# A change to a kernel

A Trainium2 kernel in raw Bass. Each change is traced through the code before it is run; then its result is given, and at the end why.

## The inputs

From the reference program:

~~~python
D_MODEL = 1024
BATCH = 1
SEQ = 256
DEPTH = 1
N_BRANCH = 4
BRANCH_W = D_MODEL // 2
DN_HEADS = 4
DN_DK = BRANCH_W // DN_HEADS
DN_DV = BRANCH_W // DN_HEADS
DN_CHUNK = 64
CONV_W = 4
GM_GROUPS = 4
GM_CH = BRANCH_W // GM_GROUPS
GM_CHUNK = 128
SW_HEADS = 8
SW_KV_HEADS = 2
SW_HD = BRANCH_W // SW_HEADS
SW_WINDOW = 128
SW_BLOCK = 128
MEM_LEN = 256
XM_HEADS = 4
XM_HD = BRANCH_W // XM_HEADS
EPS = 1e-6
NEG_INF = -1e30
IN_SPLITS = [
    3 * BRANCH_W,
    BRANCH_W,
    DN_HEADS,
    DN_HEADS,
    2 * BRANCH_W,
    BRANCH_W,
    SW_HEADS * SW_HD,
    SW_KV_HEADS * SW_HD,
    SW_KV_HEADS * SW_HD,
    BRANCH_W,
    XM_HEADS * XM_HD,
    BRANCH_W,
    N_BRANCH * D_MODEL,
]
D_IN = sum(IN_SPLITS)
DEPTH_2 = 2
N_MIXERS = 2
RMS_EPS = 1e-6
FFN_HIDDEN = 2816
Q_BLOCK = 128
NEG = -1e30
MLA_HEADS = 16
MLA_Q_LORA = 384
MLA_KV_LORA = 256
MLA_NOPE = 64
MLA_ROPE = 32
MLA_V = 64
ROPE_THETA = 10000.0
NSA_HEADS = 16
NSA_GROUPS = 4
NSA_QK = 64
NSA_V = 64
def setup_inputs(seed=0):
    out = dict(first_inputs(seed))
    for name, value in second_inputs(seed + 1).items():
        if name != "x":
            out[name + "_2"] = value
    return out
def setup_inputs(seed=0):
    import zlib
    import numpy as np
    out = dict(_drawn_inputs(seed))
    spreads = {}
    factors = {'norm_mem': 5.956,
     'sinks': 6.086,
     'ffn_norm_a_2': 8.0,
     'mix_norm_2': 8.0,
     'ffn_norm_b_2': 8.0,
     'final_norm_2': 32.648,
     'mla_q_norm_2': 8.0,
     'mla_kv_norm_2': 8.0,
     'nsa_cmp_pos_k_2': 22.44,
     'nsa_cmp_pos_v_2': 30.912,
     'rel_bias_2': 4.884}
    for name, (base, spread) in spreads.items():
        noise = np.random.default_rng([zlib.crc32(name.encode()), seed]).standard_normal(out[name].shape)
        drawn = base * np.exp(spread * noise) if base else spread * noise
        out[name] = __import__('jax').numpy.asarray(drawn.astype(out[name].dtype))
    for name, factor in factors.items():
        out[name] = (out[name] * factor).astype(out[name].dtype)
    return out
~~~

## The kernel

This version passes the check below. Parts that the changes do not touch are left out, as marked.

~~~python
import numpy as np
from contextlib import ExitStack
import concourse.bass as bass
from concourse import mybir
F32 = mybir.dt.float32
F32R = mybir.dt.float32r
ALU = mybir.AluOpType
ACT = mybir.ActivationFunctionType
AX = mybir.AxisListType
P = 128
S = 256
TT = S // P
D = 1024
KC = D // P
TW = 2048
CW = TW // KC
SLOTS = 3
EPS = 1e-6
# ... lines 19 to 22 left out
NBR = 4
DN_H = 4
SW_H, SW_KV, SW_D, SW_WIN = 8, 2, 64, 128
XM_H = 4
MLA_H, MLA_QL, MLA_KVL, MLA_N, MLA_R, MLA_V = 16, 384, 256, 64, 32, 64
# ... lines 28 to 30 left out
NCMP = (S - CMP_L) // CMP_ST + 1
BUCKETS = 32
PAIRS = TT * DN_H
def plan():
# ... lines 35 to 37 left out
    t += ["gmv0", "gmv1", "gmu0", "gmu1", "gmz0", "gmz1"]
    t += ["ba"] + [f"dn{j}" for j in range(6)] + ["dnz0", "dnz1"]
    for n in range(NBR):
        for half in range(2):
# ... lines 42 to 48 stand in the diff
    t += [f"nsao{j}" for j in range(4)]
    t += ffn_names(3)
    return t + ["pad"]
def ffn_names(f):
# ... lines 53 to 56 left out
PLAN = plan()
USED = {"ba": KC * P, "ng": KC * P, "uq0": 1536, "uq1": 1536, "uq2": 1536, "uq3": 1536}
TILE = {n: i for i, n in enumerate(PLAN)}
NT = len(PLAN)
PLAIN = [n for n in PLAN if n[0] not in "fu" and n[:4] != "gate" and n != "pad"]
UNIT = {n: i for i, n in enumerate(PLAIN)}
# ... lines 63 to 170 left out
    last = np.concatenate([win_m[:, 512:640], np.zeros((D, 64), np.float32), rope, rope[:, 16:],
                           rope[:, :16]], axis=1)
# ... lines 173 to 177 left out
    kv = wukv.reshape(MLA_KVL, MLA_H, 2, 64)
# ... lines 179 to 213 left out
def build(nc, A, out):
    ctx = ExitStack()
    with ctx:
# ... lines 217 to 224 left out
        xs = sb("xs", [P, TT, D])
        nt = sb("nt", [P, 2, KC, S], F32R)
        nth, ntl = nt[:, 0], nt[:, 1]
# ... lines 228 to 231 left out
        SCR = 14336
        with nc.sbuf_tensor("scr_a", [P, 2048], F32), nc.sbuf_tensor("nt_y", [P, 2, KC, S], F32R) as nt_y, \
                nc.sbuf_tensor("scr_b", [P, 3072], F32), nc.sbuf_tensor("nt_m", [P, 2, KC, S], F32R) as nt_m:
            pass
        scr = sb("scr", [P, SCR])
        with nc.sbuf_tensor("yth", [P, NBR, 4, S], F32R) as yth, \
                nc.sbuf_tensor("ytl", [P, NBR, 4, S], F32R) as ytl:
# ... lines 239 to 241 left out
        late = sb("late", [P, 7168])
        ps = [ctx.enter_context(nc.psum_tensor(f"ps{i}", [P, 512], F32)) for i in range(4)]
# ... lines 244 to 247 left out
        def carve(memory, sizes, base=0):
            got, at = {}, base
            for name, size in sizes:
                got[name] = memory[:, at:at + size]
                at += size
            assert at <= memory.shape[1], (at, sizes)
            return got
        def c_(name, w):
            return con[:, CON[name]:CON[name] + w]
        ident, upto, before, ones = (c_(n, P) for n in ("ident", "upto", "before", "ones"))
        causal, window = c_("causal", 256), c_("window", 256)
        used_small = [0]
        def tiny(w):
            used_small[0] += w
            assert used_small[0] <= 1000
            return small[:, used_small[0] - w:used_small[0]]
        def r3(ap, a):
            return ap.rearrange("p (a b) -> p a b", a=a)
        def vcol(name, c):
            return vec[:, VEC[name] + c:VEC[name] + c + 1]
# ... lines 268 to 270 left out
        at_s = [at_buf["s"][:, 0:512], at_buf["s"][:, 512:1024], xs[:, 0, 0:512]]
# ... lines 272 to 274 left out
        gm = carve(scr, [("u", 1024), ("z", 1024), ("v", 1024), ("w", 512), ("wt", 512), ("sq", 1024)], 2048)
        dn = carve(scr, [("cin", 3108), ("cact", 3072), ("tok", 3072), ("kb", 1024), ("rw", 512),
                         ("kt", 1024), ("qt", 1024), ("qgt", 512), ("kd", 512)])
# ... lines 278 to 284 stand in the diff
        ns["kw"] = scr[:, ns_xk_at:ns_xk_at + 2048]
        nl = carve(late, [("w1", 4096), ("y", 2048), ("vc", 1024)])
        nt_ = carve(late, [("hot", 512), ("tbl", 16), ("line", 512)], 4096)
        sems = {}
        def s_(name):
            if name not in sems:
                sems[name] = ctx.enter_context(nc.semaphore(name))
            return sems[name]
        raw_here = [s_(f"raw_here{i}") for i in range(SLOTS)]
        w_high, w_low, w_used = s_("w_high"), s_("w_low"), s_("w_used")
        bank_done = [s_("bank_done0"), s_("bank_done1")]
# ... lines 296 to 299 left out
        def split_high(act, t, i=None):
            act.wait_ge(raw_here[t % SLOTS], val(16 * (t // SLOTS + 1), by(i, 16)))
            if t >= SLOTS:
                act.wait_ge(w_used, val(t - SLOTS + 1, by(i, SLOTS)))
            n = TW if i is not None else USED.get(PLAN[t], TW)
            nc.scalar.activation(high[t % SLOTS][:, 0:n], raw[t % SLOTS][:, 0:n], ACT.Copy).then_inc(w_high, 1)
        def split_low(dve, t, i=None):
            dve.wait_ge(w_high, val(t + 1, by(i, SLOTS)))
            n = TW if i is not None else USED.get(PLAN[t], TW)
            nc.vector.tensor_tensor(low[t % SLOTS][:, 0:n], raw[t % SLOTS][:, 0:n],
                                    high[t % SLOTS][:, 0:n].bitcast(F32), ALU.subtract).then_inc(w_low, 1)
        def plain_free(name):
            return UNIT[name] // 2
        def bank_of(name):
            return 4 + UNIT[name] % 2
        class Chain:
            def __init__(self, eng, name):
                self.eng, self.sem, self.n = eng, s_(name), 0
            def mark(self, ins):
                ins.then_inc(self.sem, 1)
                self.n += 1
            def link(self, ins):
                self.mark(ins)
                self.eng.wait_ge(self.sem, self.n)
            def join(self):
                self.eng.wait_ge(self.sem, self.n)
        as3 = lambda ap, n: ap.rearrange("p (t c) -> p t c", t=n)
        NTM, NTY = (nt_m[:, 0], nt_m[:, 1]), (nt_y[:, 0], nt_y[:, 1])
        TURNS = {
            "mem": (xs, 8, "mem", nth, ntl), "pre": (xs, 8, "pre", nth, ntl),
# ... lines 330 to 337 stand in the diff
        }
        turn_at, n_ = {}, 0
        for name, spec in TURNS.items():
            turn_at[name] = n_
            n_ += (spec[1] + 1) // 2
        turned, turn_high, turn_low = s_("turned"), s_("turn_high"), s_("turn_low")
# ... lines 344 to 346 left out
        def pe_turn(pe, name, waits={}):
            src = TURNS[name][0]
            for b, count, chunks in turn_banks(name):
                if b in waits:
                    pe.wait_ge(*waits[b])
                for c in chunks:
                    for t in range(TT):
                        at = 256 * (c - 2 * b) + P * t
                        last = nc.tensor.transpose(ps[b][:, at:at + P], src[:, t, P * c:P * c + P], ident)
                last.then_inc(turned, 1)
        def act_turn(act, name):
            _, _, gain, high_, _ = TURNS[name]
            for b, count, chunks in turn_banks(name):
                act.wait_ge(turned, count)
                if gain is None:
                    n = len(chunks)
                    last = nc.scalar.activation(high_[:, 2 * b:2 * b + n, :], r3(ps[b][:, 0:256 * n], n), ACT.Copy)
                else:
                    for c in chunks:
                        at = 256 * (c - 2 * b)
                        last = nc.scalar.activation(high_[:, c, :], ps[b][:, at:at + 256], ACT.Copy,
                                                    scale=vcol(gain, c))
                last.then_inc(turn_high, 1)
        def dve_turn(dve, name):
            _, _, gain, high_, low_ = TURNS[name]
            for b, count, chunks in turn_banks(name):
                dve.wait_ge(turn_high, count)
                if gain is None:
                    n = len(chunks)
                    last = nc.vector.tensor_tensor(low_[:, 2 * b:2 * b + n, :], r3(ps[b][:, 0:256 * n], n),
                                                   high_[:, 2 * b:2 * b + n, :].bitcast(F32), ALU.subtract)
                else:
                    for c in chunks:
                        at = 256 * (c - 2 * b)
                        last = nc.vector.scalar_tensor_tensor(
                            out=low_[:, c, :], in0=ps[b][:, at:at + 256], scalar=vcol(gain, c),
                            in1=high_[:, c, :].bitcast(F32), op0=ALU.mult, op1=ALU.subtract)
                last.then_inc(turn_low, 1)
        def turn_done(name):
            return turn_at[name] + len(turn_banks(name))
# ... lines 387 to 390 left out
        PARTS = 4
        def updated(name, part=PARTS - 1):
            return PARTS * UPDATES.index(name) + part + 1
# ... lines 394 to 401 stand in the diff
        norm_rs = {n: tiny(TT) for n in NORMS}
        half_rs = {n: tiny(TT) for n in LATE}
        power = tiny(16)
# ... lines 405 to 409 left out
        def act_norm(act, name):
            src = norm_src.get(name, x)
            for t in range(TT):
                if name == "mem":
                    act.wait_ge(mem_here[t], 16)
                if name == "pre":
                    act.wait_ge(x_here, 16)
                if name in NORM_OF:
                    act.wait_ge(x_ready, updated(NORM_OF[name], 2 + t if by_rows(name) else PARTS - 1))
                nc.scalar.activation(xs[:, t, :], src[:, t, :], ACT.Square,
                                     accum_out=norm_ss[name][:, t:t + 1]).then_inc(norm_sum, 1)
# ... lines 421 to 429 left out
        def root_here(eng, name, t=TT - 1):
            eng.wait_ge(norm_root, TT * NORMS.index(name) + t + 1)
        def dve_norm(dve, name, gain=None):
            src = norm_src.get(name, x)
            for t in range(TT):
                root_here(dve, name, t)
                root = norm_rs[name][:, t:t + 1]
                if gain is None:
                    ins = nc.vector.tensor_scalar(xs[:, t, :], src[:, t, :], root, None, ALU.mult)
                else:
                    ins = nc.vector.scalar_tensor_tensor(out=xs[:, t, :], in0=src[:, t, :], scalar=root, in1=gain,
                                                         op0=ALU.mult, op1=ALU.mult)
                ins.then_inc(norm_scaled, 1)
        def pe_norm(pe, name):
            n = SCALED.index(name)
            for t in range(TT):
                pe.wait_ge(norm_scaled, TT * n + t + 1)
                for b, _, chunks in turn_banks(name):
                    for c in chunks:
                        at = 256 * (c - 2 * b) + P * t
# ... lines 450 to 456 stand in the diff
        root_row = scr[:, SCR - 256:SCR]
        def late_bank(name, c):
            bank = ps[((6, 7, 0, 2) if by_rows(name) else (0, 1, 2, 3))[c // 2]]
            return bank[:, S * (c % 2):S * (c % 2) + S]
        def late_at(name, chunk):
            return KC * LATE.index(name) + chunk + 1
        def pair_at(name, chunk):
            return PARTS * LATE.index(name) + chunk // 2 + 1
        def pe_late_turn(pe, name, t, chunks, part):
            pe.wait_ge(x_ready, updated(NORM_OF[name], part))
            for c in chunks:
                ins = nc.tensor.transpose(late_bank(name, c)[:, P * t:P * t + P], x[:, t, P * c:P * c + P], ident)
                if t == TT - 1 and c % 2:
                    ins.then_inc(late_turned, 1)
# ... lines 471 to 473 left out
        def act_late_turn(act, name, chunks):
            for c in chunks:
                if c % 2 == 0:
                    act.wait_ge(late_turned, pair_at(name, c))
                ins = nc.scalar.activation(nth[:, c, :], late_bank(name, c), ACT.Copy, scale=vcol(LATE_GAIN[name], c))
                if c % 2:
                    ins.then_inc(late_high, 1)
        def dve_late_turn(dve, name, chunks):
            for c in chunks:
                dve.wait_ge(late_high, pair_at(name, c))
                nc.vector.scalar_tensor_tensor(out=ntl[:, c, :], in0=late_bank(name, c), scalar=vcol(LATE_GAIN[name], c),
                                               in1=nth[:, c, :].bitcast(F32), op0=ALU.mult,
# ... lines 486 to 492 stand in the diff
            nc.gpsimd.tensor_scalar(half_rs[name], norm_rs[name], 0.5, 1.0, ALU.mult, ALU.mult)
            for t in range(TT):
# ... lines 495 to 512 stand in the diff
            nc.tensor.matmul(out_, stat[0], mov[1], start=False, stop=False, skip_group_check=True)
            return nc.tensor.matmul(out_, stat[1], mov[0], start=False, stop=last, skip_group_check=True)
        def slot(t, k, w):
            return [h[t % SLOTS][:, 0:k * w].rearrange("p (k w) -> p k w", k=k) for h in (high, low)]
        def weights_here(pe, t, i=None):
            pe.wait_ge(w_low, val(t + 1, by(i, SLOTS)))
        def turned_chunk(pe, name, k):
# ... lines 520 to 522 left out
            elif name is not None and k % 2 == 0:
                pe.wait_ge(turn_low, turn_at[name] + k // 2 + 1)
        def by_feature(out_, wt, col, act_, ks, k0=0, pe=None, after=None):
            for k in range(ks):
                turned_chunk(pe, after, k)
                last = split_product(out_, [w[:, k, col:col + P] for w in wt],
                                     [a[:, k0 + k, :] for a in act_], k == 0, k == ks - 1)
            return last
# ... lines 531 to 538 left out
        def by_token(out_, wt, col, n, act_, ks, t, k0=0, pe=None, after=None):
            for k in range(ks):
                turned_chunk(pe, after, k)
                last = split_product(out_, [a[:, k0 + k, P * t:P * t + P] for a in act_],
                                     [w[:, k, col:col + n] for w in wt], k == 0, k == ks - 1)
            return last
        NT_ = (nth, ntl)
        def pe_plain(pe, name, kind, after=None, acts=NT_):
            t, out_ = TILE[name], ps[bank_of(name)]
            weights_here(pe, t)
            if UNIT[name] >= 2:
                pe.wait_ge(bank_done[UNIT[name] % 2], plain_free(name))
            if kind == "F":
                for j in range(2):
                    last = by_feature(out_[:, S * j:S * j + S], slot(t, KC, CW), P * j, acts, KC, 0, pe,
                                      None if j else after)
            elif kind == "T":
                for j in range(TT):
                    last = by_token(out_[:, CW * j:CW * j + CW], slot(t, KC, CW), 0, CW, acts, KC, j, 0, pe,
                                    None if j else after)
            elif kind == "FT":
                by_feature(out_[:, 0:S], slot(t, KC, CW), 0, NT_, KC)
                for j in range(TT):
                    last = by_token(out_[:, S + P * j:S + P * j + P], slot(t, KC, CW), P, P, NT_, KC, j)
            elif kind == "TF":
                for j in range(TT):
                    by_token(out_[:, P * j:P * j + P], slot(t, KC, CW), 0, P, NT_, KC, j, 0, pe,
                             None if j else after)
                last = by_feature(out_[:, S:2 * S], slot(t, KC, CW), P, NT_, KC)
            else:
                last = by_feature(out_[:, 0:S], slot(t, KC, P), 0, NT_, KC)
            last.then_inc(w_used, 1)
        def pe_half(pe, name, kind, j):
            t, out_ = TILE[name], ps[bank_of(name)]
            if j == 0:
                weights_here(pe, t)
                pe.wait_ge(bank_done[UNIT[name] % 2], plain_free(name))
            if kind == "F":
                last = by_feature(out_[:, S * j:S * j + S], slot(t, KC, CW), P * j, NT_, KC)
            else:
# ... lines 579 to 584 stand in the diff
        def bank_read(name, ins):
            ins.then_inc(bank_done[UNIT[name] % 2], 1)
        def wait_bank(eng, name):
            eng.wait_ge(bank_done[UNIT[name] % 2], UNIT[name] // 2 + 1)
# ... lines 589 to 595 left out
        for h in range(SW_H):
            kv = h // (SW_H // SW_KV)
            UNITS.append(dict(q=sw["q"][:, S * (h // 2):S * (h // 2) + S], k=padded(sw["k"], kv, h % 2),
                              v=[r3(sw["v"], TT)[:, t, 64 * kv:64 * kv + 64] for t in range(TT)],
                              d=64, causal=True, mask=window, scale=SW_D ** -0.5))
# ... lines 601 to 613 stand in the diff
        at_scored, at_max, at_exp, at_turned, at_out, at_read = (
            s_(n) for n in ("at_scored", "at_max", "at_exp", "at_turned", "at_out", "at_read"))
        at_copied = [s_("at_copied0"), s_("at_copied1")]
        RING = 6
        at_mx, at_nm, at_sum, at_inv, at_sinkexp = ([tiny(TT) for _ in range(RING)] for _ in range(5))
# ... lines 619 to 627 left out
        def pe_y(pe, name, c):
            src, b = TURNS[name][0], c // 2
            if c == 4:
                pe.wait_ge(turn_low, y_turned(name, 0))
# ... lines 632 to 717 left out
        def copy_probs(eng, a):
# ... lines 719 to 724 left out
            else:
                ins = nc.scalar.activation(at_p[1][:, 0:w], ps[3][:, 0:w], ACT.Copy)
            ins.then_inc(at_copied[a % 2], 1)
        def act_units(act, first, n, lead, sinks=False, y=None):
            for a in range(first, first + n + 2):
# ... lines 730 to 733 left out
                if a < first + n:
# ... lines 735 to 739 left out
                        act.wait_ge(at_read, a - RING + 1)
                    src = at_s[b] if u["causal"] else ps[a % 2]
                    if sinks:
                        nc.scalar.activation(at_sinkexp[r], at_nm[r], ACT.Exp,
# ... lines 744 to 750 stand in the diff
                if y and off == 0 and b >= 0:
                    act_y(act, y, b)
            if y:
                act_y(act, y, 3)
        def dve_units(dve, ch, first, n, evac, lead, sinks=False, y=None):
            for a in range(first, first + n + 4):
                if a == first + 2:
                    lead()
                if a < first + n:
# ... lines 760 to 769 left out
                    else:
                        for t in (1, 0):
                            ch.mark(nc.vector.tensor_reduce(at_mx[r][:, t:t + 1], ps[a % 2][:, cols_of(u, t)],
                                                            AX.X, ALU.max))
                    ch.join()
# ... lines 775 to 780 stand in the diff
                if first <= a - 4:
                    b, r = a % 2, (a - 4) % RING
                    dve.wait_ge(at_exp, a - 3)
                    if sinks:
# ... lines 785 to 795 left out
        def rep(ap, n):
            return ap.unsqueeze(1).broadcast_to([ap.shape[0], n, ap.shape[1]])
# ... lines 798 to 801 left out
        def act_step(act, name):
            if TILE[name] + 2 < NT:
                split_high(act, TILE[name] + 2)
        def dve_step(dve, name):
            if TILE[name] + 2 < NT:
                split_low(dve, TILE[name] + 2)
# ... lines 808 to 832 left out
        pair = lambda ap, n: ap[:, P * n:P * n + P]
# ... lines 834 to 872 left out
        QUARTERS = [(tt, half) for half in range(2) for tt in range(TT)]
        def pe_ffn(pe, f, follow=None):
# ... lines 875 to 973 left out
        def act_ffn(act, f, follow=None):
# ... lines 975 to 1034 left out
        def dve_ffn(dve, f, follow=None):
# ... lines 1036 to 1156 left out
        def merge_split_low(dve, t, i):
            dve.wait_ge(w_high, val(t + 1, by(i, 6)))
            nc.vector.tensor_tensor(low[t % SLOTS][:], raw[t % SLOTS][:], high[t % SLOTS][:].bitcast(F32),
                                    ALU.subtract).then_inc(w_low, 1)
        def dve_merge_branch(dve, n, i=None):
            for half in range(2):
# ... lines 1163 to 1167 left out
                dve.wait_ge(w_used, val(t + 3, by(i, 6)))
                for b in range(2):
# ... lines 1170 to 1175 left out
                        .then_inc(mg_mul, 1)
                    dve.wait_ge(mg_mul, val(q + 1, by(i, 4)))
                    if n == 0 and i is None:
                        ins = nc.vector.tensor_copy(mg["m"][:, c], mg["prod"][:, c])
# ... lines 1180 to 1196 stand in the diff
        (ns_w1, ns_tbl, ns_line, ns_linec, ns_lined, ns_bias, ns_hid, ns_hc, ns_kc, ns_kcd, ns_vc,
         ns_vcd, ns_cs, ns_cm, ns_ce, ns_posed, ns_ct, ns_ctc, ns_co, ns_cy, ns_zero, ns_pos, ns_pos0, ns_gt) = (
            s_("ns_" + n) for n in ("w1", "tbl", "line", "linec", "lined", "bias", "hid", "hc", "kc",
                                    "kcd", "vc", "vcd", "cs", "cm", "ce", "posed", "ct", "ctc", "co", "cy", "zero",
# ... lines 1201 to 1251 left out
        def _(pool):
# ... lines 1253 to 1262 left out
            nc.gpsimd.tensor_scalar(gm_ms, gm_ss, 1.0 / BW, EPS, ALU.mult, ALU.add).then_inc(gm_mean, 1)
            pool.wait_ge(gm_mean, 1)
            nc.gpsimd.tensor_tensor(gm_rs, gm_ms, power[:, 0:TT], ALU.pow).then_inc(gm_root, 1)
# ... lines 1266 to 1268 left out
            nc.gpsimd.tensor_scalar(d_ms, d_ss, 1.0, EPS, ALU.mult, ALU.add).then_inc(dn_mean, 1)
            pool.wait_ge(dn_mean, 1)
            nc.gpsimd.tensor_tensor(d_rs, d_ms, power, ALU.pow).then_inc(dn_root, 1)
            pool.wait_ge(dn_osum, 1)
            nc.gpsimd.tensor_scalar(d_om, d_os, 1.0 / P, EPS, ALU.mult, ALU.add).then_inc(dn_omean, 1)
            pool.wait_ge(dn_omean, 1)
            nc.gpsimd.tensor_tensor(d_or, d_om, power[:, 0:PAIRS], ALU.pow).then_inc(dn_oroot, 1)
            pool.wait_ge(turn_low, turn_done("ya"))
            pool.dma_start(mg["post"], A["post"]).then_inc(mg_post, 16)
            pool.wait_ge(norm_sum, TT * (NORMS.index("post") + 1))
            nc.gpsimd.tensor_scalar(norm_ms["post"], norm_ss["post"], 1.0 / D, EPS, ALU.mult, ALU.add)\
                .then_inc(norm_mean, TT)
            pool.wait_ge(norm_mean, TT * (NORMS.index("post") + 1))
# ... lines 1282 to 1293 stand in the diff
            pool.dma_start(w2s[:, :, :], A["w2"]).then_inc(ns_w1, 16)
            pool.dma_start(poss[:, :, :], A["pos"]).then_inc(ns_w1, 16)
            pool.dma_start(nt_["hot"][0:BIAS_ROWS, :], A["hot"]).then_inc(ns_tbl, 16)
            pool.dma_start(nt_["tbl"][0:BIAS_ROWS, :], A["bucket_bias"]).then_inc(ns_tbl, 16)
            nc.gpsimd.memset(ns["ks"], 0.0).then_inc(zeroed, 1)
# ... lines 1299 to 1321 left out
        def _(act):
# ... lines 1323 to 1431 left out
            nc.scalar.activation(d_wt, ps[2][:, :], ACT.Copy).then_inc(dn_wc, 1)
            act.wait_ge(dn_o0, 2)
            nc.scalar.activation(d_S, ps[6][:, :], ACT.Copy).then_inc(dn_sc, 1)
# ... lines 1435 to 1443 left out
            for j in range(4):
# ... lines 1445 to 1447 left out
                for t in range(TT):
                    last = nc.scalar.activation(xs[:, t, CW * j:CW * j + CW], o[:, t, :], ACT.Square,
                                                accum_out=post_ss[:, 4 * t + j:4 * t + j + 1])
# ... lines 1451 to 1482 stand in the diff
                nc.scalar.activation(mk_[0:64, 4 * b:4 * b + 4:2, :], r3(ps[4 + b][0:64, :], 2), ACT.Copy)\
                    .then_inc(ml_ka, 1)
            act.wait_ge(ml_v, 1)
            nc.scalar.activation(as3(ml["v"], TT)[:, 0, 0:512], ps[2][:, :], ACT.Copy).then_inc(ml_va, 1)
            def act_v():
                act_step(act, "uv")
                act.wait_ge(ml_v, 3)
                nc.scalar.activation(as3(ml["v"], TT)[:, 1, 0:512], ps[4][:, :], ACT.Copy).then_inc(ml_va, 1)
# ... lines 1491 to 1528 left out
        def _(dve):
# ... lines 1530 to 1596 left out
            nc.vector.tensor_tensor(gm["sq"], gm["sq"], gm["u"], ALU.mult).then_inc(gm_y, 1)
            dve.wait_ge(gm_high, 1)
            nc.vector.tensor_tensor(ytl[:, 1], r3(gm["sq"], 4), yth[:, 1].bitcast(F32), ALU.subtract)\
# ... lines 1600 to 1664 left out
            nc.vector.tensor_tensor(r3(dn["kd"], 4), tok[:, 0, 4:8, :], bc(d_ekd[:, 0:4], P), ALU.mult)
# ... lines 1666 to 1743 left out
            for j in range(4):
# ... lines 1745 to 1747 left out
                if j == 3:
                    nc.vector.tensor_reduce(norm_ss["post"], r3(post_ss, TT), AX.X, ALU.add).then_inc(norm_sum, TT)
# ... lines 1750 to 1755 left out
            for j in range(PARTS):
                c = slice(CW * j, CW * j + CW)
                for t in range(TT):
                    last = nc.vector.scalar_tensor_tensor(out=x[:, t, c], in0=as3(mg["o"], TT)[:, t, c],
                                                          scalar=norm_rs["post"][:, t:t + 1], in1=x[:, t, c],
                                                          op0=ALU.mult, op1=ALU.add)
                last.then_inc(x_ready, 1)
# ... lines 1763 to 1787 stand in the diff
                    uq_here(dve, j, b)
                    if j + b:
# ... lines 1790 to 1795 stand in the diff
                nc.vector.tensor_copy(mk_[0:64, 4 * b + 1:4 * b + 4:2, :], r3(ps[4 + b][64:128, :], 2))\
                    .then_inc(ml_kd, 1)
            dve.wait_ge(ml_v, 2)
            nc.vector.tensor_copy(as3(ml["v"], TT)[:, 0, 512:1024], ps[3][:, :]).then_inc(ml_vd, 1)
            def dve_v():
                dve_step(dve, "uv")
                dve.wait_ge(w_used, TILE["uv"] + 1)
                nc.vector.tensor_copy(as3(ml["v"], TT)[:, 1, 512:1024], ps[5][:, :]).then_inc(ml_vd, 1)
# ... lines 1804 to 1908 left out
        def _(pe):
# ... lines 1910 to 2032 left out
                last = nc.tensor.matmul(pair(ps[6], h), pair(dn["kd"], h), pair(d_u, h), start=True, stop=True)
# ... lines 2034 to 2040 left out
            for h in range(DN_H):
                nc.tensor.matmul(pair(ps[0], h), pair(dn["qgt"], h), pair(d_S, h), start=True, stop=False,
                                 skip_group_check=True)
                last = nc.tensor.matmul(pair(ps[0], h), pair(d_A, 4 + h), pair(d_vn, h), start=False, stop=True,
                                        skip_group_check=True)
# ... lines 2046 to 2051 left out
            pe.wait_ge(turn_low, turn_done("ya"))
# ... lines 2053 to 2057 left out
                    pe_merge_gates(pe, 1, half, i)
                    pe_merge_up(pe, 1, half, i)
            pe.wait_ge(mg_sig, 4 * NBR)
            for j in range(4):
# ... lines 2062 to 2104 stand in the diff
                pe.wait_ge(ml_va, 1)
                pe.wait_ge(ml_vd, 1)
            def v_here():
                pe.wait_ge(ml_va, 2)
                pe.wait_ge(ml_vd, 2)
# ... lines 2110 to 2196 left out
~~~

## The check

Each version is built for the chip and then run in the instruction-level simulator with its race detector on. The run must end, and the outputs must be finite and agree with the reference within bounds. A version can fail by a data race, a semaphore race, a deadlock, NaN or inf, wrong values, a read of memory that it has not written, or a refusal by the build. The simulator fills memory that was never written with NaN and refuses most reads of bytes that still belong to an earlier tile.

## Change 1, to the kernel above

~~~diff
--- before.py
+++ after.py
@@ -42,7 +42,7 @@
             t += [f"gate{n}{half}0", f"gate{n}{half}1", f"up{n}{half}"]
     t += [f"out{j}" for j in range(4)]
     t += ffn_names(0)
-    t += ["mlain2", "mlain0", "mlain1"] + [f"uq{j}" for j in range(4)] + ["uk", "uv"]
+    t += ["mlain0", "mlain1", "mlain2"] + [f"uq{j}" for j in range(4)] + ["uk", "uv"]
     t += [f"mlao{j}" for j in range(4)]
     t += ffn_names(1) + ffn_names(2)
     t += ["nkc", "nvc", "nq0", "ng", "nq1", "nq2", "nq3", "nks", "nvs", "nkw", "nvw"]
@@ -278,7 +278,11 @@
         mg = carve(scr, [("sg", 2048), ("prod", 2048), ("m", 2048), ("o", 2048), ("post", 1024)])
         ff = carve(scr, [("sg", 512), ("h", 512), ("g", 512), ("u", 512)])
         ml = carve(scr, [("buf", 2048), ("q", 4096), ("k", 4096), ("v", 2048), ("y", 2048)])
-        mlc = carve(late, [("c", 1280), ("rot", 512), ("kr", 512)])
+        mlc = carve(late, [("rot", 512), ("kr", 512)], 1280)
+        mls = carve(late, [("kv", 512), ("kvn", 512), ("diag", 512)], 4352)
+        mlb = carve(scr, [("sq", 1280), ("rows", 512)])
+        ch_ = yth.rearrange("p n k s -> p (n k) s")[:, 4:9]
+        cl_ = ytl.rearrange("p n k s -> p (n k) s")[:, 0:5]
         ns = carve(scr, [("buf", 2048), ("q", 2048), ("ks", 2048), ("vs", 512), ("vw", 512), ("xk", 1280),
                          ("xv", 1280), ("bias", 4096)])
         ns_xk_at = 2048 + 2048 + 2048 + 512 + 512
@@ -330,8 +334,6 @@
             "ym": (as3(xm["y"], TT), 4, None, yth[:, 3], ytl[:, 3]),
             "yc": (as3(sw["y"], TT), 4, None, yth[:, 2], ytl[:, 2]),
             "ya": (as3(dn["kt"], TT), 4, None, yth[:, 0], ytl[:, 0]),
-            "mx0": (xs, 8, "mx0", nth, ntl),
-            "mlc": (as3(mlc["c"], TT), 5, "qn", nth, ntl),
             "mly": (as3(ml["y"], TT), 8, None) + NTY,
             "mx1": (xs, 8, "mx1", nth, ntl),
             "nsy": (as3(nl["y"], TT), 8, None) + NTY,
@@ -394,8 +396,9 @@
         def by_rows(name):
             return NORM_OF[name].startswith("ffn")
         NORMS = ["mem", "pre", "post", "f0", "mx0", "f1", "f2", "mx1", "f3", "final"]
-        SCALED = ["mem", "pre", "mx0", "mx1", "final"]
-        LATE = ["f0", "f1", "f2", "f3"]
+        SCALED = ["mem", "pre", "mx1", "final"]
+        LATE = ["f0", "mx0", "f1", "f2", "f3"]
+        SPREAD = ["f0", "f1", "f2", "f3"]
         norm_src = {"mem": scr[:, 0:TT * D].rearrange("p (t c) -> p t c", t=TT)}
         norm_ss = {n: tiny(TT) for n in NORMS}
         norm_ms = {n: tiny(TT) for n in NORMS}
@@ -450,7 +453,7 @@
                         last = nc.tensor.transpose(ps[b][:, at:at + P], xs[:, t, P * c:P * c + P], ident)
                     if t == TT - 1:
                         last.then_inc(turned, 1)
-        LATE_GAIN = {"f0": "fa0", "f1": "fb0", "f2": "fa1", "f3": "fb1"}
+        LATE_GAIN = {"f0": "fa0", "mx0": "mx0", "f1": "fb0", "f2": "fa1", "f3": "fb1"}
         late_turned, late_high, late_low, late_diag, late_spread, late_root = (
             s_("late_" + n) for n in ("turned", "high", "low", "diag", "spread", "root"))
         diag = scr[:, SCR - 512:SCR - 256].rearrange("p (t c) -> p t c", t=TT)
@@ -486,7 +489,7 @@
                                                op1=ALU.subtract).then_inc(late_low, 1)
         def pool_late_root(pool, name):
             pool_norm(pool, name)
-            n = LATE.index(name)
+            n = SPREAD.index(name)
             root_here(pool, name)
             if n:
                 pool.wait_ge(late_spread, n)
@@ -495,18 +498,18 @@
                 nc.gpsimd.tensor_scalar(diag[:, t, :], ident, norm_rs[name][:, t:t + 1], 1.0, ALU.mult, ALU.mult)\
                     .then_inc(late_diag, 1)
         def pe_late_root(pe, name):
-            n = LATE.index(name)
+            n = SPREAD.index(name)
             pe.wait_ge(late_diag, TT * (n + 1))
             pe.wait_ge(late_low, late_at(name, KC - 1))
             for t in range(TT):
                 last = nc.tensor.matmul(ps[0][:, P * t:P * t + P], ones, diag[:, t, :], start=True, stop=True)
             last.then_inc(late_spread, 1)
         def act_late_root(act, name):
-            n = LATE.index(name)
+            n = SPREAD.index(name)
             act.wait_ge(late_spread, n + 1)
             nc.scalar.activation(root_row[:, :], ps[0][:, 0:S], ACT.Copy).then_inc(late_root, 1)
         def root_row_here(eng, name):
-            eng.wait_ge(late_root, LATE.index(name) + 1)
+            eng.wait_ge(late_root, SPREAD.index(name) + 1)
         root_two = root_row[:, :].unsqueeze(1).broadcast_to([P, 2, S])
         def split_product(out_, stat, mov, first, last):
             nc.tensor.matmul(out_, stat[0], mov[0], start=first, stop=False, skip_group_check=True)
@@ -579,6 +582,32 @@
                 last = by_token(out_[:, CW * j:CW * j + CW], slot(t, KC, CW), 0, CW, NT_, KC, j)
             if j:
                 last.then_inc(w_used, 1)
+        def pe_first_feature(pe, name, norm):
+            t, out_ = TILE[name], ps[bank_of(name)]
+            w = slot(t, KC, CW)
+            weights_here(pe, t)
+            pe.wait_ge(bank_done[UNIT[name] % 2], plain_free(name))
+            def with_high(j, ks):
+                for k in ks:
+                    pe.wait_ge(late_high, pair_at(norm, k))
+                    for h in range(2):
+                        nc.tensor.matmul(out_[:, S * j:S * j + S], w[1 - h][:, k, P * j:P * j + P], nth[:, k, :],
+                                         start=j + k + h == 0, stop=False, skip_group_check=True)
+            def with_low(j, ks):
+                for k in ks:
+                    pe.wait_ge(late_low, late_at(norm, k))
+                    last = nc.tensor.matmul(out_[:, S * j:S * j + S], w[0][:, k, P * j:P * j + P], ntl[:, k, :],
+                                            start=False, stop=k == KC - 1, skip_group_check=True)
+                return last
+            with_high(0, range(4))
+            pe_late_turn(pe, norm, 1, range(4, KC), 3)
+            with_high(1, range(4))
+            with_low(0, range(4))
+            with_low(1, range(4))
+            with_high(0, range(4, KC))
+            with_high(1, range(4, KC))
+            with_low(0, range(4, KC))
+            with_low(1, range(4, KC)).then_inc(w_used, 1)
         def read_bank(eng, name):
             eng.wait_ge(w_used, TILE[name] + 1)
             return ps[bank_of(name)]
@@ -601,13 +630,14 @@
         for h in range(MLA_H):
             UNITS.append(dict(q=r3(ml["q"], MLA_H)[0:96, h, :], k=r3(ml["k"], MLA_H)[0:96, h, :],
                               v=[r3(ml["v"], TT)[:, t, 64 * h:64 * h + 64] for t in range(TT)],
-                              d=64, causal=True, mask=causal, scale=(MLA_N + MLA_R) ** -0.5))
+                              d=64, causal=True, mask=causal, scale=None))
         for kk, vv in (("ks", "vs"), ("kw", "vw")):
             for h in range(NSA_H):
                 g = h // NSA_R
                 UNITS.append(dict(q=ns["q"][:, S * (h // 2):S * (h // 2) + S], k=padded(ns[kk], g, h % 2),
                                   v=[r3(ns[vv], TT)[:, t, 64 * g:64 * g + 64] for t in range(TT)],
                                   d=64, causal=True, mask=r3(ns["bias"], NSA_H)[:, h, ::-1], scale=NSA_D ** -0.5))
+        q_scale, q_negscale = tiny(TT), tiny(TT)
         XM0, SW0 = 0, XM_H
         MLA0 = SW0 + SW_H
         NSA0 = MLA0 + MLA_H
@@ -744,7 +774,8 @@
                                              bias=row[:, ROW["sink"] + a - first:ROW["sink"] + a - first + 1])
                     for t in (1, 0):
                         c = cols_of(u, t)
-                        last = nc.scalar.activation(at_s[b][:, c], src[:, c], ACT.Exp, scale=u["scale"],
+                        scale = q_scale[:, t:t + 1] if u["scale"] is None else u["scale"]
+                        last = nc.scalar.activation(at_s[b][:, c], src[:, c], ACT.Exp, scale=scale,
                                                     bias=at_nm[r][:, t:t + 1], accum_out=at_sum[r][:, t:t + 1])
                     last.then_inc(at_exp, 1)
                 b, off = divmod(a - (first + n - 2 * KC) - 9, 4)
@@ -775,6 +806,8 @@
                     if sinks:
                         ins = nc.vector.tensor_scalar(at_nm[r], at_mx[r], -u["scale"],
                                                       neg_sink[:, a - first:a - first + 1], ALU.mult, ALU.min)
+                    elif u["scale"] is None:
+                        ins = nc.vector.tensor_tensor(at_nm[r], at_mx[r], q_negscale, ALU.mult)
                     else:
                         ins = nc.vector.tensor_scalar(at_nm[r], at_mx[r], -u["scale"], None, ALU.mult)
                     ins.then_inc(at_max, 1)
@@ -1180,17 +1213,19 @@
                     else:
                         ins = nc.vector.tensor_tensor(mg["m"][:, c], mg["m"][:, c], mg["prod"][:, c], ALU.add)
                     ins.then_inc(mg_add, 1)
-        (ml_ss, ml_ms, ml_rs, ml_cs, ml_q, ml_qa, ml_qd, ml_ka, ml_kd, ml_va, ml_vd, ml_krd, ml_v) = (
-            s_("ml_" + n) for n in ("ss", "ms", "rs", "cs", "q", "qa", "qd", "ka", "kd", "va",
-                                    "vd", "krd", "v"))
+        (ml_chigh, ml_sum, ml_ms, ml_rs, ml_diag, ml_spread, ml_rows, ml_kvm, ml_kvhigh, ml_kvlow, ml_kr,
+         ml_krd, ml_q, ml_qa, ml_qd, ml_ka, ml_kd, ml_va, ml_vd, ml_v) = (
+            s_("ml_" + n) for n in ("chigh", "sum", "ms", "rs", "diag", "spread", "rows", "kvm", "kvhigh",
+                                    "kvlow", "kr", "krd", "q", "qa", "qd", "ka", "kd", "va", "vd", "v"))
         def uq_here(eng, j, b):
             if b:
                 eng.wait_ge(w_used, TILE[f"uq{j}"] + 1)
             else:
                 eng.wait_ge(ml_q, j + 1)
-        m_ss, m_ms, m_rs = tiny(4), tiny(4), tiny(4)
-        mc = as3(mlc["c"], TT)
-        MLC = [(t, c) for c in (slice(0, MLA_QL), slice(MLA_QL, MLA_QL + MLA_KVL)) for t in range(TT)]
+        m_e, m_ms, m_rs = tiny(TT), tiny(4), tiny(4)
+        m_sq, m_kv, m_kvn = r3(mlb["sq"], 5), r3(mls["kv"], 2), r3(mls["kvn"], 2)
+        m_diag, m_rows = r3(mls["diag"], 4), mlb["rows"]
+        MLA_SCALE = (MLA_N + MLA_R) ** -0.5
         mq, mk_ = r3(ml["q"], MLA_H), r3(ml["k"], MLA_H)
         mrot = mlc["rot"]
         rope_ = c_("rope", S)
@@ -1282,12 +1317,14 @@
             nc.gpsimd.tensor_tensor(norm_rs["post"], norm_ms["post"], power[:, 0:TT], ALU.pow).then_inc(norm_root, TT)
             pool_late_root(pool, "f0")
             pool_norm(pool, "mx0")
-            for n, w in enumerate((MLA_QL, MLA_KVL)):
-                c = slice(TT * n, TT * n + TT)
-                pool.wait_ge(ml_ss, TT * n + TT)
-                nc.gpsimd.tensor_scalar(m_ms[:, c], m_ss[:, c], 1.0 / w, EPS, ALU.mult, ALU.add).then_inc(ml_ms, 1)
-                pool.wait_ge(ml_ms, n + 1)
-                nc.gpsimd.tensor_tensor(m_rs[:, c], m_ms[:, c], power[:, 0:TT], ALU.pow).then_inc(ml_rs, 1)
+            pool.wait_ge(ml_ms, 2)
+            nc.gpsimd.tensor_tensor(m_rs, m_ms, power[:, 0:4], ALU.pow).then_inc(ml_rs, 1)
+            pool.wait_ge(ml_rs, 1)
+            for n, root in enumerate([norm_rs["mx0"][:, t:t + 1] for t in range(TT)]
+                                     + [m_rs[:, TT + t:TT + t + 1] for t in range(TT)]):
+                nc.gpsimd.tensor_scalar(m_diag[:, n, :], ident, root, 1.0, ALU.mult, ALU.mult).then_inc(ml_diag, 1)
+            pool.wait_ge(ml_kr, 1)
+            pool.dma_start(mk_[64:96, :, :], rep(mlc["kr"][64:96, S:2 * S], MLA_H)).then_inc(ml_krd, 16)
             pool_late_root(pool, "f1")
             pool.wait_ge(x_ready, updated("mla"))
             pool.dma_start(nl["w1"], A["w1"].rearrange("p m w -> p (m w)")).then_inc(ns_w1, 16)
@@ -1451,32 +1488,33 @@
                 last.then_inc(post_squared, 1)
             act_late_turn(act, "f0", range(KC))
             act_norm(act, "f0")
-            act_ffn(act, 0)
-            act_norm(act, "mx0")
-            act_turn(act, "mx0")
-            act_step(act, "mlain2")
-            for j in range(2):
+            act_ffn(act, 0, "mx0")
+            for j in range(3):
                 name = f"mlain{j}"
                 act_step(act, name)
-                bank_read(name, nc.scalar.activation(mc[:, :, CW * j:CW * j + CW], r3(read_bank(act, name), TT),
-                                                     ACT.Copy))
-            wait_bank(act, "mlain0")
-            wait_bank(act, "mlain1")
-            wait_bank(act, "mlain2")
-            for n, (t, c) in enumerate(MLC):
-                w = c.stop - c.start
-                nc.scalar.activation(xs[:, 0, 0:w] if n % 2 else xs[:, 1, 0:w], mc[:, t, c], ACT.Square,
-                                     accum_out=m_ss[:, n:n + 1]).then_inc(ml_ss, 1)
-                if n == 1:
-                    act.wait_ge(ml_ss, 2)
-            act_turn(act, "mlc")
+                bank = read_bank(act, name)
+                for c in (2 * j, 2 * j + 1):
+                    src = bank[:, S * (c % 2):S * (c % 2) + S]
+                    if c < 3:
+                        nc.scalar.activation(ch_[:, c, :], src, ACT.Copy, scale=vcol("qn", c))
+                    elif c < 5:
+                        nc.scalar.activation(m_kv[:, c - 3, :], src, ACT.Copy, scale=vcol("kvn", c - 3))
+                    if c < 5:
+                        last = nc.scalar.activation(m_sq[:, c, :], src, ACT.Square)
+                last.then_inc(ml_chigh, 1)
             for j in range(4):
                 act_step(act, f"uq{j}")
+                if j == 2:
+                    act.wait_ge(ml_kvm, 1)
+                    nc.scalar.activation(ch_[:, 3:5, :], m_kvn, ACT.Copy).then_inc(ml_kvhigh, 1)
                 for b in range(2):
                     uq_here(act, j, b)
                     h = 4 * j + 2 * b
                     nc.scalar.activation(mq[0:64, h:h + 2, :], r3(ps[2 * (j % 2) + b][0:64, :], 2), ACT.Copy)\
                         .then_inc(ml_qa, 1)
+                if j == 1:
+                    act.wait_ge(ml_spread, 1)
+                    nc.scalar.activation(m_rows, ps[7][:, :], ACT.Copy).then_inc(ml_rows, 1)
             act_step(act, "uk")
             act.wait_ge(w_used, TILE["uk"] + 1)
             for b in range(4):
@@ -1763,25 +1801,26 @@
                 if j:
                     dve_late_turn(dve, "f0", (j - 1,))
             dve_late_turn(dve, "f0", range(3, KC))
-            dve_ffn(dve, 0)
-            dve_norm(dve, "mx0")
-            dve_turn(dve, "mx0")
+            dve_ffn(dve, 0, "mx0")
             def rotate(bank, n, dst):
                 a = mrot[:, 0:n * S]
                 ch.link(nc.vector.tensor_tensor(r3(a, n)[64:128], r3(bank, n)[64:128], rep(rope_[64:128], n),
                                                 ALU.mult))
                 return nc.vector.tensor_tensor(dst, r3(a, n)[64:96], r3(a, n)[96:128], ALU.add)
+            for j in range(2):
+                name = f"mlain{j}"
+                dve_step(dve, name)
+                dve.wait_ge(ml_chigh, j + 1)
+                for c in range(2 * j, min(2 * j + 2, 3)):
+                    src = ps[bank_of(name)][:, S * (c % 2):S * (c % 2) + S]
+                    last = nc.vector.scalar_tensor_tensor(out=cl_[:, c, :], in0=src, scalar=vcol("qn", c),
+                                                          in1=ch_[:, c, :].bitcast(F32), op0=ALU.mult,
+                                                          op1=ALU.subtract)
+                bank_read(name, last)
             dve_step(dve, "mlain2")
-            bank = read_bank(dve, "mlain2")
-            ch.link(rotate(bank[:, S:2 * S], 1, r3(mlc["kr"][64:96, 0:S], 1)))
-            bank_read("mlain2", nc.vector.tensor_copy(mc[:, :, 2 * CW:2 * CW + P], r3(bank[:, 0:S], TT)))
-            dve_step(dve, "mlain0")
-            nc.vector.tensor_copy(mk_[64:96, :, :], rep(mlc["kr"][64:96, 0:S], MLA_H)).then_inc(ml_krd, 1)
-            dve_step(dve, "mlain1")
-            for n, (t, c) in enumerate(MLC):
-                dve.wait_ge(ml_rs, n // TT + 1)
-                nc.vector.tensor_scalar(mc[:, t, c], mc[:, t, c], m_rs[:, n:n + 1], None, ALU.mult).then_inc(ml_cs, 1)
-            dve_turn(dve, "mlc")
+            dve.wait_ge(ml_chigh, 3)
+            bank_read("mlain2", rotate(ps[bank_of("mlain2")][:, S:2 * S], 1, r3(mlc["kr"][64:96, 0:S], 1)))
+            wait_bank(dve, "mlain2")
             for j in range(4):
                 dve_step(dve, f"uq{j}")
                 for b in range(2):
@@ -1790,6 +1829,26 @@
                         dve.wait_ge(ml_qd, 2 * j + b)
                     h = 4 * j + 2 * b
                     rotate(ps[2 * (j % 2) + b], 2, mq[64:96, h:h + 2, :]).then_inc(ml_qd, 1)
+                    if j + b == 0:
+                        root_here(dve, "mx0")
+                        ch.link(nc.vector.tensor_scalar(m_e, norm_ms["mx0"], EPS, None, ALU.mult))
+                        dve.wait_ge(ml_sum, 1)
+                        for n, width in enumerate((MLA_QL, MLA_KVL)):
+                            c = slice(TT * n, TT * n + TT)
+                            nc.vector.scalar_tensor_tensor(out=m_ms[:, c], in0=ps[6][:, c], scalar=1.0 / width,
+                                                           in1=m_e, op0=ALU.mult, op1=ALU.add).then_inc(ml_ms, 1)
+                if j == 1:
+                    dve.wait_ge(ml_rows, 1)
+                    nc.vector.tensor_tensor(m_kvn, m_kv, rep(m_rows[:, S:2 * S], 2), ALU.mult).then_inc(ml_kvm, 1)
+                    nc.vector.tensor_tensor(mlc["kr"][64:96, S:2 * S], mlc["kr"][64:96, 0:S], m_rows[64:96, 0:S],
+                                            ALU.mult).then_inc(ml_kr, 1)
+                    dve.wait_ge(ml_rs, 1)
+                    ch.mark(nc.vector.tensor_scalar(q_scale, m_rs[:, 0:TT], MLA_SCALE, None, ALU.mult))
+                    ch.link(nc.vector.tensor_scalar(q_negscale, m_rs[:, 0:TT], -MLA_SCALE, None, ALU.mult))
+                if j == 2:
+                    dve.wait_ge(ml_kvhigh, 1)
+                    nc.vector.tensor_tensor(cl_[:, 3:5, :], m_kvn, ch_[:, 3:5, :].bitcast(F32), ALU.subtract)\
+                        .then_inc(ml_kvlow, 1)
             dve_step(dve, "uk")
             dve.wait_ge(w_used, TILE["uk"] + 1)
             for b in range(4):
@@ -2062,43 +2121,58 @@
                 pe_plain(pe, f"out{j}", "T", {a: (mg_low, n) for a, _, n in MERGED} if j == 0 else None, NTM)
             for part in range(PARTS - 1):
                 pe_late_turn_both(pe, "f0", part)
-            pe_ffn(pe, 0)
-            pe_norm(pe, "mx0")
-            pe_plain(pe, "mlain2", "TF", "mx0")
-            pe_plain(pe, "mlain0", "T")
-            pe_plain(pe, "mlain1", "T")
-            pe_turn(pe, "mlc", {0: (ml_cs, TT), 1: (ml_cs, 2 * TT)})
+            pe_ffn(pe, 0, "mx0")
+            pe_first_feature(pe, "mlain0", "mx0")
+            pe_plain(pe, "mlain1", "F")
+            pe_plain(pe, "mlain2", "F")
+            wait_bank(pe, "mlain0")
+            wait_bank(pe, "mlain1")
+            C_ = (ch_, cl_)
             for j in range(4):
                 t = TILE[f"uq{j}"]
                 weights_here(pe, t)
-                if j == 1:
-                    pe.wait_ge(turn_low, turn_done("mlc"))
                 for b in range(2):
                     if j >= 2:
                         pe.wait_ge(ml_qa, 2 * (j - 2) + b + 1)
                         pe.wait_ge(ml_qd, 2 * (j - 2) + b + 1)
                     for c in range(2):
                         last = by_feature(ps[2 * (j % 2) + b][:, S * c:S * c + S], slot(t, 3, 512), P * (2 * b + c),
-                                          NT_, 3, 0, pe, None if j + b + c else "mlc")
+                                          C_, 3)
                     last.then_inc(w_used if b else ml_q, 1)
-            for name in ("mlain2", "mlain0", "mlain1"):
-                wait_bank(pe, name)
+                    if j + b == 0:
+                        pe.wait_ge(ml_chigh, 3)
+                        for n, chunks in enumerate((range(3), range(3, 5))):
+                            for tt in range(TT):
+                                for c in chunks:
+                                    at = TT * n + tt
+                                    last = nc.tensor.matmul(ps[6][:, at:at + 1], m_sq[:, c, P * tt:P * tt + P],
+                                                            ones[:, 0:1], start=c == chunks[0], stop=c == chunks[-1])
+                        last.then_inc(ml_sum, 1)
+                if j == 1:
+                    pe.wait_ge(ml_diag, 4)
+                    for n in range(4):
+                        last = nc.tensor.matmul(pair(ps[7], n), ones, m_diag[:, n, :], start=True, stop=True)
+                    last.then_inc(ml_spread, 1)
+            wait_bank(pe, "mlain2")
+            pe.wait_ge(ml_ms, 2)
+            pe.wait_ge(ml_rows, 1)
+            pe.wait_ge(ml_kvlow, 1)
             t = TILE["uk"]
             weights_here(pe, t)
             for c in range(8):
-                last = by_feature(ps[4 + c // 2][:, S * (c % 2):S * (c % 2) + S], slot(t, 2, D), P * c, NT_, 2, 3)
+                last = by_feature(ps[4 + c // 2][:, S * (c % 2):S * (c % 2) + S], slot(t, 2, D), P * c, C_, 2, 3)
             last.then_inc(w_used, 1)
             t = TILE["uv"]
             weights_here(pe, t)
             pe.wait_ge(ml_qa, 8)
             pe.wait_ge(ml_qd, 8)
             def v_part(n, bank):
-                return by_token(bank[:, :], slot(TILE["uv"], 2, D), 512 * (n % 2), 512, NT_, 2, n // 2, 3)
+                return by_token(bank[:, :], slot(TILE["uv"], 2, D), 512 * (n % 2), 512, C_, 2, n // 2, 3)
             v_part(0, ps[2]).then_inc(ml_v, 1)
             v_part(1, ps[3]).then_inc(ml_v, 1)
             pe.wait_ge(ml_ka, 4)
             pe.wait_ge(ml_kd, 4)
-            pe.wait_ge(ml_krd, 1)
+            pe.wait_ge(ml_krd, 16)
             def rest_of_v():
                 v_part(2, ps[4]).then_inc(ml_v, 1)
                 v_part(3, ps[5]).then_inc(w_used, 1)
~~~

### Trace

1. Hunks in order.
 - Plan: `mlain2, mlain0, mlain1` becomes `mlain0, mlain1, mlain2`.
 - Carves: `mlc` shrinks to late 1280..2304. New are `mls` at late 4352..5888, `mlb` at scr 0..1792, and `ch_`/`cl_` over `yth`/`ytl`.
 - TURNS loses `mx0` and `mlc`. SCALED loses `mx0`, LATE gains it, and SPREAD and a gain entry appear.
 - Late-root helpers index SPREAD. `pe_first_feature` is new.
 - MLA units get `scale=None`, with `q_scale`/`q_negscale` used in ACT and DVE.
 - New `ml_*` semaphores and tinies.
 - Pool: one pow, four diagonals, one DMA of rotated k.
 - ACT, DVE and PE: feature-major mlain, sums in ps[6], spread in ps[7], `C_` operands for uq, uk and uv.

2. Tile order. `act_step("mlain0")` splits tile+2, which is mlain2, then uq0, then uq1. DVE takes the same order, so `w_high` and `w_low` count up with the plan. `split_high` waits `w_used` for t'-2, where t' = mlain0+2: this is the tile before mlain0. PE finishes it without needing the later split. The order closes.

3. Late counts. LATE now has five names. `late_at` gives 8 per name and `pair_at` gives 4 per name. `act_late_turn` increments once per odd chunk and `dve_late_turn` once per chunk, so with mx0 at index 1 its chunks use high 5..8 and low 9..16. Would root counts slip? `late_diag`, `late_spread` and `late_root` are raised only for names with a root row, and SPREAD leaves mx0 out, so f1 has index 1. This agrees. `turn_at` is accumulated from TURNS, so removing both users together leaves no gap. SCALED drops mx0 where `dve_norm` and `pe_norm` for it are also dropped.

4. Removed `act_norm(act, "mx0")`: who raises `norm_sum` for `pool_norm(pool, "mx0")`? The call must be inside `act_ffn(act, 0, "mx0")`, whose body is left out. Likewise the transposes of parts 0..2 lie in `pe_ffn(..., "mx0")`. `pe_first_feature` itself issues t=1, chunks 4..7, part 3. This line cannot be settled from print, and no printed line contradicts it.

5. `pe_first_feature` accumulation. The start flag is true only for j=0, k=0, h=0. It clears the bank's bits on all four quadrants. The j=1 columns S..2S then find clear bits and overwrite, as the Trainium skill's PSUM page describes for groups with disjoint columns. Later k add. Each j gets low·nth, high·nth, then high·ntl for k 0..7, which are the three products of `split_product`. The transposes between go to late banks (6, 7, 0, 2), not to 4 or 5. Reads wait on `late_high` and `late_low` per chunk.
 Could the mlain0 bank still hold an FFN quarter that the last update reads? `with_high(0, range(4))` runs before the part 3 wait, and the FFN's banks are left out. That question stays open.

6. The mlain banks. ACT waits `w_used` through `read_bank`, reads, then raises `ml_chigh`. DVE waits `ml_chigh` j+1 before reading, so the engines do not meet in one bank. For j=0 chunks 0,1 give `ch_`, `cl_`; for j=1 chunk 2 gives both and chunk 3 gives `m_kv[0]`; for j=2 chunk 4 gives `m_kv[1]` and chunk 5 is the rotary part. Host columns 512..640, then 64 zeros, then rope, put rope at partitions 64..95 and its swap at 96..127, as `rotate` reads. One `bank_read` per name comes after both readers. mlain2 shares mlain0's bank and `pe_plain` waits `plain_free`. This closes.

7. uq0 operands. PE waits the banks of mlain0 and mlain1, which follow DVE's `cl_` writes, which follow ACT's `ch_` writes. All three q chunks exist. Five-chunk views 4:9 and 0:5 fit in 16 chunks. What else overlays `yth` is left out. Old PE reads of `yth` precede mlain0's `w_used` in issue order, and the skill says matmuls complete in order.

8. Sums. PE after uq0 b=0 waits `ml_chigh` 3. Then four groups in ps[6] columns 0..3 run one after another with start and stop, so a later start harms no open group. Late chunks 0,1 in ps[6] were read before PE's last `late_low` wait. m_sq sits over `ff` buffers; the FFN's readers precede part 3 of `x_ready`, which PE waits before mlain0's `w_used`.

9. Arithmetic. With c = r·c_raw, the normalised value is c_raw/√(mean(c_raw²)+EPS/r²), and 1/r² is `norm_ms["mx0"]`. `m_e = norm_ms*EPS` matches. Squares are taken without gain, correctly. q columns are 0..1 of `m_ms`, kv columns 2..3. The diagonals are r for t=0,1 and kv roots for t=0,1, so `m_rows` 0..255 scales rope-k by r and 256..511 scales kv. q is left unscaled and its positive row root enters `q_scale`; the max times `q_negscale` is the right bias. The -1e30 mask stays huge and finite after scaling.

10. Pool. It waits `ml_ms` 2, and both increments come from DVE in order. norm_rs mx0 is ordered through `root_here(dve)` and then `ml_ms`, so Pool's own cores are covered. `m_rs` has its own wait on `ml_rs`. The DMA waits `ml_kr`, reads 32 partitions broadcast over 16 heads, and writes mk_[64:96]. A source may repeat, the types agree, and PE waits the full 16. Destination partitions differ from ACT's and DVE's mk_[0:64].

11. Cycle test. ACT at uq1 waits `ml_spread`; PE needs `ml_diag` 4; Pool needs `ml_ms` 2; DVE needs `ml_sum`, which PE raises in uq0 after `ml_chigh` 3, already issued by ACT. DVE at uq1 waits `ml_rows` from ACT. ACT at uq2 first performs `act_step("uq2")`, needing uq1's `w_used`, which PE raised before its diagonal wait, and then waits `ml_kvm`, which DVE issues at the end of uq1. DVE's step for uq2 finds `w_high` ready. `ml_kvhigh` comes before ACT's uq2 copies. No cycle.

12. PSUM reuse. uk writes banks 4..7 after `wait_bank` mlain2 (and mlain1 earlier), `ml_ms` 2 for ps[6], `ml_rows` for ps[7]. `ml_kvlow` covers `ch_` and `cl_` chunks 3,4. uq0 and uq1 banks 0..3 follow the late reads and the final update.

13. Operands. `m_rows[64:96]` and `kr[64:96]` share a quadrant. `ps[6]` is the only PSUM input of its instruction. `mrot` reuse by uq0 follows `wait_bank(dve, "mlain2")`. `q_scale` is marked, and the following link waits for both writes before DVE's later increments reach ACT. An ACTIVATE may take scale and bias as [P,1] pointers. Is `VEC["kvn"]` present? The table is left out; formerly chunks 3,4 were read past `qn`.

14. Space. `mlb` and `mls` are carves within 14336 and 7168 words. The tinies grow by a few words. The semaphores grow by seven, total unseen.

15. Forecast. Every printed chain closes. The riskiest new access is mlain0's first write before the last FFN update; it is guarded for its plain bank by `pe.wait_ge(bank_done[...], plain_free(name))`, while the FFN's own banks are unseen. The likeliest result is a pass.

Verdict before the run: it passes the check (chance of passing: 77 in 100).

### Result

The version passed the check.

## Why change 1 passed

A near version failed with a data race:

~~~text
RaceCondition: Single-core race (core 0)
WRITE(late) without proper synchronization with prior op READ(late) which is DVE instruction #494, but this WRITE is only synchronized with DVE instructions through #493.
Prior Instruction I-2638 : DVE TensorTensor wait:S[dve_chain]>=103 out=[dt.float32@late_set+460544:[[7168, 32], [1, 256]]] in=[dt.float32@late_set+460032:[[7168, 32], [1, 256]], dt.float32@late_set+689408:[[7168, 32], [1, 256]]] op=AluOpType.add  update:S[bank_done0]++1
[cut]
~~~

From that version to this one:

~~~diff
--- before.py
+++ after.py
@@ -1821,4 +1821,5 @@
             dve.wait_ge(ml_chigh, 3)
             bank_read("mlain2", rotate(ps[bank_of("mlain2")][:, S:2 * S], 1, r3(mlc["kr"][64:96, 0:S], 1)))
+            wait_bank(dve, "mlain2")
             for j in range(4):
                 dve_step(dve, f"uq{j}")
~~~

The easiest break is reuse of `mrot`. The mlain2 `rotate` writes `mrot` with its multiply, links, then its add reads `r3(a, n)[64:96]` and `r3(a, n)[96:128]`. The uq0 `rotate` opens with a multiply that writes the same words, and the guard `if j + b:` gives it no `ml_qd` wait. That add raises only `bank_done0`, through `bank_read("mlain2", ...)`; `wait_bank(dve, "mlain2")` waits for exactly that count before the loop.

The near version lacks that line. Its message names the prior read, I-2638: an add, updating `bank_done0`, with inputs at offset 1280 of partitions 64 and 96 (460032 - 64·7168 and 689408 - 96·7168), which is `rot`, and output 512 words later, which is `kr`. The write is not named; it is likely uq0's first multiply. "only synchronized ... through #493" fits: the chain wait covers the multiply, not the add.

The deciding rule comes from the message: a DVE write over words an earlier DVE instruction reads needs a wait that covers that instruction, or an explicit drain. In the kernel before the change, `ch.link(rotate(...))` gave this wait. The Trainium skill measures stale same-engine read-after-write, not this write-after-read; harm on the chip was not run.

The trace in hindsight. The forecast was right. Step 13 decided it: "`mrot` reuse by uq0 follows `wait_bank(dve, "mlain2")`", in one clause, while step 15 ranked another access as riskiest. Step 4 (the inside of `act_ffn` and `pe_ffn` with `"mx0"`), step 5 (the FFN's banks, and `by_rows("mx0")`, which rests on the unseen `NORM_OF`), step 7 (overlays of `yth`) and step 13's `VEC["kvn"]` rested on left-out lines. The pass settles these for the simulator only.

To carry over. When a change drops a `ch.link` around the last reader of a scratch buffer, find the wait that covers that reader, not just the instruction before it, ahead of the next DVE write to the buffer, and check the first loop trip where a guard such as `if j + b:` skips the wait.
